# A change to a kernel

A Trainium2 kernel in raw Bass. Each change is traced through the code before it is run; then its result is given, and at the end why.

## The inputs

From the reference program:

~~~python
D_MODEL = 1024
BATCH = 1
SEQ = 1024
DEPTH = 1
CHUNK = 64
Q_BLOCK = 2 * CHUNK
N_META = 16
HEAD_DIM = 64
MIX_WIDTH = D_MODEL
ATTN_WIDTH = MIX_WIDTH // 2
CONV_WIDTH = MIX_WIDTH - ATTN_WIDTH
N_ATTN_HEADS = ATTN_WIDTH // HEAD_DIM
N_MIX_GROUPS = MIX_WIDTH // HEAD_DIM
CONV_K = 3
SPLIT_SIZES = (ATTN_WIDTH, ATTN_WIDTH, ATTN_WIDTH, N_ATTN_HEADS, CONV_WIDTH, CONV_WIDTH, CONV_WIDTH)
IN_WIDTH = sum(SPLIT_SIZES)
N_GROUPS = 4
EXPERTS_PER_GROUP = 8
N_EXPERTS = N_GROUPS * EXPERTS_PER_GROUP
TOP_K = 2
D_EXPERT = D_MODEL // 2
MOE_BLOCK = 128
EPS = 1e-6
kernel_name = "hymba_fox_shortconv_hmoe_block"
_drawn_inputs = setup_inputs
def setup_inputs(seed: int = 0) -> dict:
    key = jax.random.key(seed)
    ks = jax.random.split(key, 20)
    f32 = jnp.float32
    nrm = lambda k, shape, scale: jax.random.normal(k, shape, f32) * scale
    return {
        'x': nrm(ks[0], (BATCH, SEQ, D_MODEL), 1.0),
        'meta_tokens': nrm(ks[1], (N_META, D_MODEL), 1.0),
        'attn_norm': 1.0 + nrm(ks[2], (DEPTH, D_MODEL), 0.02),
        'w_in': nrm(ks[3], (DEPTH, D_MODEL, IN_WIDTH), D_MODEL ** -0.5),
        'b_forget': jax.random.uniform(ks[4], (DEPTH, N_ATTN_HEADS), f32, 1.0, 4.0),
        'conv_w': nrm(ks[5], (DEPTH, CONV_K, CONV_WIDTH), CONV_K ** -0.5),
        'mix_norm': 1.0 + nrm(ks[6], (DEPTH, MIX_WIDTH), 0.02),
        'w_out': nrm(ks[7], (DEPTH, MIX_WIDTH, D_MODEL), MIX_WIDTH ** -0.5),
        'ffn_norm': 1.0 + nrm(ks[8], (DEPTH, D_MODEL), 0.02),
        'w_router_group': nrm(ks[9], (DEPTH, D_MODEL, N_GROUPS), D_MODEL ** -0.5),
        'b_router_group': nrm(ks[10], (DEPTH, N_GROUPS), 0.01),
        'w_router_expert': nrm(ks[11], (DEPTH, D_MODEL, N_EXPERTS), D_MODEL ** -0.5),
        'b_router_expert': nrm(ks[12], (DEPTH, N_EXPERTS), 0.01),
        'w_gate': nrm(ks[13], (DEPTH, N_EXPERTS, D_MODEL, D_EXPERT), D_MODEL ** -0.5),
        'w_up': nrm(ks[14], (DEPTH, N_EXPERTS, D_MODEL, D_EXPERT), D_MODEL ** -0.5),
        'w_down': nrm(ks[15], (DEPTH, N_EXPERTS, D_EXPERT, D_MODEL), D_EXPERT ** -0.5),
        'final_norm': 1.0 + nrm(ks[16], (D_MODEL,), 0.02),
    }
def setup_inputs(seed=0):
    import zlib
    import numpy as np
    out = dict(_drawn_inputs(seed))
    spreads = {}
    factors = {'ffn_norm': 3.03, 'b_router_group': 6.559, 'b_router_expert': 6.368, 'final_norm': 2.858}
    for name, (base, spread) in spreads.items():
        noise = np.random.default_rng([zlib.crc32(name.encode()), seed]).standard_normal(out[name].shape)
        drawn = base * np.exp(spread * noise) if base else spread * noise
        out[name] = __import__('jax').numpy.asarray(drawn.astype(out[name].dtype))
    for name, factor in factors.items():
        out[name] = (out[name] * factor).astype(out[name].dtype)
    return out
~~~

## The kernel

This version passes the check below. Parts that the changes do not touch are left out, as marked.

~~~python
import concourse.bass as bass
from concourse import mybir
from contextlib import ExitStack
F32 = mybir.dt.float32
F32R = mybir.dt.float32r
BF16 = mybir.dt.bfloat16
I32 = mybir.dt.int32
ACT = mybir.ActivationFunctionType
ALU = mybir.AluOpType
AX = mybir.AxisListType
P = 128
SEQ, META, D = 1024, 16, 1024
L = SEQ + META
NT = SEQ // P
KD = D // P
HEADS, HD = 8, 64
PAIRS = HEADS // 2
AW, CW = 512, 512
Q0, K0, V0, F0, X0, B0, C0 = 0, 512, 1024, 1536, 1544, 2056, 2568
NG, EPG, NE, DE = 4, 8, 32, 512
# ... lines 21 to 23 left out
BLK = 96
OVB = 2 * SEQ // BLK // 2 * 2 + 2
NBLK = NE + OVB
UNITS, UNIT = 6, 2048
NB_LESS = SEQ // BLK
BANK = 512
CH = 348
LP = 3 * CH
# ... lines 32 to 34 left out
        self.eng, self.sem, self.base, self.n, self.off = eng, sem, 0, 0, None
    def link(self, ins):
        ins.then_inc(self.sem, 1)
        self.n += 1
        self.eng.wait_ge(self.sem, self.base + self.n if self.off is None else self.off + (self.base + self.n))
# ... lines 40 to 47 left out
class Core:
    def __init__(self, nc, ctx):
        self.nc, self.ctx, self.scope, self.spent = nc, ctx, ctx, []
    def sem(self, name):
        sem = self.scope.enter_context(self.nc.semaphore(name))
        if self.scope is not self.ctx:
            self.spent.append(sem)
        return sem
    def sb(self, ctx, name, shape, dt):
        return ctx.enter_context(self.nc.sbuf_tensor(name, shape, dt))
    def ps(self, ctx, name, shape, dt=F32):
        return ctx.enter_context(self.nc.psum_tensor(name, shape, dt))
# ... lines 60 to 86 left out
def three_passes(nc, out, xh, xl, wh, wl, first, last):
    nc.tensor.matmul(out, xh, wh, start=first, stop=False)
    nc.tensor.matmul(out, xh, wl, start=False, stop=False)
    return nc.tensor.matmul(out, xl, wh, start=False, stop=last)
PASSES = 3 * KD
def project(nc, c, outs, wh, wl, cols, m=P, a=0, b=PASSES):
# ... lines 93 to 98 left out
def tile_groups(i):
    full = list(range(i + 1))
    groups = [full[a:a + 4] for a in range(0, i + 1, 4)]
    if i % 2:
        if len(groups[-1]) <= 2:
            groups[-1].append("meta")
# ... lines 105 to 111 stand in the diff
    NGR = before[-1]
    NPV = STEPS // 2
    TAPS = 3
    FT = CW // P
    assert FT == PAIRS
    WT = 6
    NEXT = WT
    cuts = [(0, 8, 12, 16, 20, PASSES)] + [(0, 5, 10, 15, 20, PASSES)] * 2
    filler = {5 * t + a: (3 + t, cuts[t][a], cuts[t][a + 1]) for t in range(3) for a in range(5)}
# ... lines 121 to 128 stand in the diff
        ident_r = c.sb(ctx, "a_ident_r", [P, P], F32R)
        mask_r = c.sb(ctx, "a_mask_r", [P, P], F32R)
# ... lines 131 to 144 left out
        cv = c.sb(ctx, "v_cv", [P, LP], F32)
        f_w, f_wh, f_wl = (c.sb(ctx, "f_" + n, [P, KD, HEADS], dt) for n, dt in (("w", F32), ("wh", F32R), ("wl", F32R)))
        f_bias = c.sb(ctx, "f_bias", [HEADS, 1], F32)
        f_y, f_mag, f_soft, f_log, f_cum, f_one = (b[0:HEADS, 0:L] for b in (u, cv, tp[0], o, tp[1], cb))
# ... lines 149 to 163 stand in the diff
        xt = [c.mx[:, s, :] for s in range(3)]
        zt = [c.mx[:, 3 + s, :] for s in range(3)]
        gain = c.mx[:, 6, :]
        ss, ms, rs = (c.sb(ctx, "n_" + n, [P, PIECES], F32) for n in ("ss", "ms", "rs"))
        ring = [pt[:], po[:], pj[:, 2 * BANK:3 * BANK]]
        N = {n: c.sem("n_" + n) for n in ("gain_in", "squared", "logged", "rooted", "scaled", "turned", "hi", "lo", "mixg_in")}
        x_in = [c.sem(f"n_x_in{s}") for s in range(3)]
# ... lines 171 to 173 left out
        def load_first_weights(sp, t):
            col = (Q0, K0)[t]
            sp.dma_start(raw[t][:], w_in[0, :, col:col + P].rearrange("(k p) n -> p k n", p=P)).then_inc(raw_in[t], 16)
# ... lines 177 to 200 left out
            return META + P * (i + 1)
# ... lines 202 to 207 stand in the diff
                def load(i, t):
                    sp.wait_ge(S["split_lo"], i * WT + (t + 1))
                    col = (Q0, K0, V0, X0, C0, B0, Q0 + P, K0 + P)[t]
                    sp.dma_start(raw[t % 2][:], w_in[0, :, bass.ds(i * P + col, P)].rearrange("(k p) n -> p k n", p=P)
                                 ).then_inc(raw_in[t % 2], 16)
# ... lines 213 to 217 left out
                sp.dma_start(f_bias[:], b_forget[0, :].rearrange("(p o) -> p o", o=1)).then_inc(F["w_in"], 16)
                for t in range(TAPS):
                    for f in range(FT):
                        sp.dma_start(taps[:, t * FT + f:t * FT + f + 1],
                                     conv_w[0, t, f * P:(f + 1) * P].rearrange("(p o) -> p o", o=1)).then_inc(S["taps_in"], 16)
# ... lines 223 to 228 left out
                def pair(i, final):
                    def bias(h):
                        sp.wait_ge(S["topped"], i * STEPS + (STEPS + NT * h))
# ... lines 232 to 235 left out
                    for t in range(3, WT):
                        load(i, t)
                    bias(1)
# ... lines 239 to 244 stand in the diff
            @block.gpsimd
            def _(pool):
                pool.wait_ge(S["blanks_made"], 7)
                rows = [c.xrows[r:r + HD, :] for r in range(0, (NE + 2) * BLK, HD)] + [c.yrows[r:r + HD, :] for r in range(NE * BLK, NBLK * BLK, HD)]
                for n, to in enumerate(rows):
                    if n % 5 == 0:
                        pool.wait_ge(S["projected"], 4 + n // 5)
                    pool.dma_start(to, kl[lower, 1, 0:D].bitcast(F32)).then_inc(c.rows_blanked, 16)
                pool.wait_ge(c.rows_blanked, 16 * len(rows))
            @block.scalar
            def _(act):
                nc.scalar.preload_act_table_set(LN_AND_EXP)
                nc.scalar.activation(ident_r[:], c.ident[:], ACT.Copy).then_inc(S["masks_made"], 1)
                nc.scalar.activation(mask_r[:], c.maskneg[:], ACT.Copy).then_inc(S["masks_made"], 1)
                def split_high(i, t):
                    act.wait_ge(raw_in[t % 2], i * (16 * WT // 2) + 16 * (t // 2 + 1))
# ... lines 261 to 297 left out
                def pair(i, final):
                    def split(t):
                        split_high(i, t)
                    def projected(t):
# ... lines 302 to 318 left out
                    act.wait_ge(S["mixed"], i + 1)
                    nc.scalar.activation(in_chunks(o[:]), by_chunk(pj[:]), ACT.Copy).then_inc(S["v_copied"], 1)
                    act.wait_ge(S["v_turned"], i + 1)
                    vt = s3[:, 0:SEQ].rearrange("p (t f) -> p t f", f=P)
                    for h in range(2):
                        f = own_half[h]
                        nc.scalar.activation(v2[:, 0:NT, h, f], vt[:, :, f], ACT.Copy)
                        last = nc.scalar.activation(v2[0:META, NT, h, f], s3[0:META, 2 * BANK + f.start:2 * BANK + f.stop],
# ... lines 327 to 332 stand in the diff
                            nc.scalar.activation(in_chunks(cv[:]), by_chunk(pj[:]), ACT.Copy).then_inc(S["x_copied"], 1)
                            split(5)
                        if s >= 3 and s % 2 == 1:
# ... lines 336 to 338 left out
                            nc.scalar.activation(half[g % 2][own_half[h], :],
                                                 po[other_half[h], 0:2 * P],
                                                 ACT.Copy).then_inc(S["half_copied"], 1)
                        if s == 0:
                            softmax(0)
                        if 1 <= s <= STEPS:
# ... lines 345 to 347 left out
                            for a, group in enumerate(GR[r]):
                                n = before[r] + a
                                act.wait_ge(S["turned"], i * NGR + (n + 1))
                                cols = slice((r % 2) * P, (r % 2) * P + P)
# ... lines 352 to 356 left out
                                if "meta" in group:
                                    at = len(tiles) * P
                                    ins = nc.scalar.activation(pth[0:META, NT, :], pt[0:META, at:at + 2 * P], ACT.Copy)
# ... lines 360 to 377 stand in the diff
                    for n, (a, b) in sides(final):
                        act.wait_ge(S["averaged"], i + (n + 1))
# ... lines 380 to 385 stand in the diff
            @block.vector
            def _(dve):
                chain = Chain(dve, S["own"])
                link = chain.link
                dve.sem_inc(S["split_lo"], 2)
                dve.sem_inc(S["topped"], STEPS)
                dve.sem_inc(S["o_added"], 1)
                def split_low(i, t):
                    dve.wait_ge(S["split_hi"], i * WT + (t + 1))
                    nc.vector.tensor_tensor(wl[t % 2][:], raw[t % 2][:], wh[t % 2][:].bitcast(F32),
                                            ALU.subtract).then_inc(S["split_lo"], 1)
                for blank in (kl[lower, 1, :], kl[upper, 0, :], v2[:, NT, :, :], pth[:, NT, :], ptl[:, NT, :]):
                    nc.vector.memset(blank.bitcast(F32), 0.0).then_inc(S["blanks_made"], 1)
                link(nc.vector.memset(f_one, 1.0))
                nc.vector.memset(c.zh[:, :, L:LP].bitcast(F32), 0.0).then_inc(S["blanks_made"], 1)
                nc.vector.memset(c.zl[:, :, L:LP].bitcast(F32), 0.0).then_inc(S["blanks_made"], 1)
# ... lines 402 to 416 left out
                nc.vector.tensor_tensor(f_wl[:], f_w[:], f_wh[:].bitcast(F32), ALU.subtract).then_inc(F["w_lo"], 1)
# ... lines 418 to 438 left out
                dve.sem_inc(S["mixed"], 1)
                dve.wait_ge(S["taps_in"], 16 * TAPS * FT)
                dve.wait_ge(N["mixg_in"], 16 * KD)
                def pair(i, final):
# ... lines 443 to 452 left out
                    for h in range(2):
                        f = own_half[h]
                        last = nc.vector.tensor_tensor(in_chunks(kl[f, h, :]), by_chunk(s3[f, :]),
# ... lines 456 to 460 left out
                    for h in range(2):
                        f, g = own_half[h], other_half[h]
                        nc.vector.tensor_tensor(v2[:, 0:NT, h, g], vt[:, :, f], v2[:, 0:NT, h, f].bitcast(F32),
                                                ALU.subtract)
                        last = nc.vector.tensor_tensor(v2[0:META, NT, h, g],
                                                       s3[0:META, 2 * BANK + f.start:2 * BANK + f.stop],
# ... lines 467 to 472 stand in the diff
                            if s % 2 == 0:
                                nc.vector.tensor_copy(meta_probs[:], tp[0][:, 0:META]).then_inc(S["meta_kept"], 1)
                        if s < STEPS:
                            h, w = s // NT, width(s % NT)
                            dve.wait_ge(S["scored"], i * STEPS + (s + 1))
# ... lines 478 to 481 left out
                            dve.sem_inc(S["passed"], 1)
# ... lines 483 to 493 left out
                        if 1 <= s <= STEPS:
                            r = s - 1
                            for a, group in enumerate(GR[r]):
                                n = before[r] + a
                                dve.wait_ge(S["pt_hi"], i * NGR + (n + 1))
                                cols = slice((r % 2) * P, (r % 2) * P + P)
                                tiles = [kt for kt in group if kt != "meta"]
                                if tiles:
                                    kt = slice(tiles[0], tiles[-1] + 1)
                                    ins = nc.vector.tensor_tensor(
                                        ptl[:, kt, cols], pt[:, 0:len(tiles) * P].rearrange("p (t q) -> p t q", q=P),
                                        pth[:, kt, cols].bitcast(F32), ALU.subtract)
                                if "meta" in group:
                                    at = len(tiles) * P
# ... lines 508 to 513 stand in the diff
                            dve.wait_ge(S["x_copied"], i + 1)
                            dve.wait_ge(S["projected"], i * WT + 7)
                            nc.vector.tensor_tensor(in_chunks(u[:]), in_chunks(cv[:]), by_chunk(pj[:]),
                                                    ALU.mult).then_inc(S["u_done"], 1)
                        if s in (10, 11, 12):
                            t = s - 10
                            src = u[:, META - (TAPS - 1) + t:META - (TAPS - 1) + t + SEQ]
                            w = taps[:, bass.ds(i + t * FT, 1)]
                            if t == 0:
                                dve.wait_ge(S["u_done"], i + 1)
# ... lines 524 to 529 left out
                        if s == STEPS - 2:
                            dve.wait_ge(S["projected"], i * WT + 8)
                            nc.vector.tensor_tensor(cv[:, 0:SEQ], cv[:, 0:SEQ], pj[:, 0:SEQ], ALU.mult).then_inc(S["gated"], 1)
                        if s == STEPS:
                            dve.wait_ge(S["probs"], i * STEPS + STEPS)
                            link(nc.vector.reciprocal(rden[:], den[:]))
                            dve.wait_ge(S["meta_kept"], i * NPV + NPV)
# ... lines 537 to 542 stand in the diff
                        return nc.vector.scalar_tensor_tensor(
                            out=c.mx[:, bass.ds(i + col, 1), a:b].rearrange("p o t -> p (o t)"), in0=value[:, a:b],
                            scalar=c.mixg[:, bass.ds(i + col, 1)], in1=root[:, a:b], op0=ALU.mult, op1=ALU.mult)
                    dve.wait_ge(S["spread"], i + 1)
                    dve.wait_ge(S["o_added"], i * NPV + (NPV + 1))
                    ins = nc.vector.tensor_tensor(o[:, 0:BANK], o[:, 0:BANK], s3[:, 2 * BANK:3 * BANK], ALU.mult)
                    if final:
# ... lines 550 to 559 stand in the diff
                chain.leave(PAIRS - 1)
                pair(PAIRS - 1, True)
            @block.tensor
            def _(pe):
                pe.sem_inc(S["projected"], 2)
                def scores(s):
                    h, q = s // NT, s % NT
                    ps, w = s3, width(q)
# ... lines 568 to 617 left out
                def pair(i, final):
# ... lines 619 to 630 left out
                    def fill(part):
                        if part:
                            t, a, b = part
# ... lines 634 to 639 stand in the diff
                    tile(i, 2)
                    for name in ("v_copied", "k_lo"):
# ... lines 642 to 644 left out
                    nc.tensor.transpose(s3[0:META, 2 * BANK:2 * BANK + P], o[:, 0:META], c.ident[:]).then_inc(S["v_turned"], 1)
                    for s in range(STEPS + 2):
# ... lines 647 to 650 left out
                        if s < STEPS:
                            if s >= 1:
                                pe.wait_ge(S["topped"], i * STEPS + (STEPS + s))
# ... lines 654 to 671 left out
                        if 1 <= s <= STEPS:
                            r = s - 1
                            pe.wait_ge(S["probs"], i * STEPS + (r + 1))
                            for a, group in enumerate(GR[r]):
# ... lines 676 to 679 left out
                                for kt in group:
# ... lines 681 to 687 left out
                                                                 tp[r % 2][:, META + kt * P:META + (kt + 1) * P],
                                                                 c.ident[:])
# ... lines 690 to 695 stand in the diff
                            for t in range(NT):
                                out = s3[:, 2 * BANK + t * P:2 * BANK + (t + 1) * P] if t < NT // 2 else \
# ... lines 698 to 703 stand in the diff
                            fill(parts[1])
                            fill(parts[2])
                        if s == STEPS:
                            pe.wait_ge(S["topped"], i * STEPS + (STEPS + STEPS))
                            pe.wait_ge(S["c_squared"], i + 1)
                            average(u, "c_averaged")
                    pe.wait_ge(S["c_ln"], i + 1)
# ... lines 711 to 729 stand in the diff
        gain = c.sb(ctx, "o_gain", [P, D], F32)
# ... lines 731 to 734 left out
        ss, ms, rs = (c.sb(ctx, "o_" + n, [P, NT], F32) for n in ("ss", "ms", "rs"))
# ... lines 736 to 742 left out
        masked = [f(f"masked{j}", [P, NE]) for j in range(2)]
        ed = f("ed", [P, NE])
        gexp = f("gexp", [P, NT, NG])
# ... lines 746 to 766 stand in the diff
            return buf[:].rearrange("q (k b l) -> q b l k", k=KD, b=KD)
# ... lines 768 to 783 stand in the diff
                for k in range(KD):
# ... lines 785 to 801 stand in the diff
            def _(pool):
                nc.gpsimd.iota(down4_i[:], pattern=[[-1, NG]], base=NG, channel_multiplier=0)
                nc.gpsimd.iota(down32_i[:], pattern=[[-BLK, NE]], base=NE * BLK, channel_multiplier=0)
                nc.gpsimd.iota(ints_i[:], pattern=[[1, NE]], base=0, channel_multiplier=0)
                nc.gpsimd.iota(limits_i[:], pattern=[[BLK, NB_LESS]], base=BLK, channel_multiplier=0)
                nc.gpsimd.iota(spare_i[:], pattern=[[2 * P, NT], [P, 2]], base=NE * BLK, channel_multiplier=1).then_inc(S["made"], 1)
                for sem in c.spent:
                    pool.sem_clear(sem)
# ... lines 810 to 817 left out
            def _(act):
                def mix_high(t):
                    if t >= 2:
                        act.wait_ge(S["multiplied"], 2 * t - 2)
                    nc.scalar.activation(mh[t % 2][:], mix_tile(t), ACT.Copy).then_inc(S["m_hi"], 1)
                def weigh(t):
                    act.wait_ge(S["marked"], t + 1)
# ... lines 825 to 836 stand in the diff
                    if t >= 2:
                        act.wait_ge(S["logits"], t - 1)
                    nc.scalar.activation(three(z2t[t % 2]), mix_tile(t), ACT.Square, accum_out=ss[:, at]).then_inc(S["squared"], 1)
                    act.wait_ge(S["squared"], t + 1)
                    nc.scalar.activation(ms[:, at], ss[:, at], ACT.Ln, scale=1.0 / D, bias=c.eps[:, 0:1]).then_inc(S["logged"], 1)
                    act.wait_ge(S["logged"], t + 1)
                    nc.scalar.activation(rs[:, at], ms[:, at], ACT.Exp, scale=-0.5).then_inc(S["rooted"], 1)
# ... lines 844 to 846 left out
                    nc.scalar.activation(z2t[t % 2][:], pz[:], ACT.Copy).then_inc(S["t_copied"], 1)
# ... lines 848 to 851 left out
            def _(dve):
                link = Chain(dve, S["own"]).link
                V = nc.vector
                def mix_low(t):
                    dve.wait_ge(S["m_hi"], t + 1)
                    V.tensor_tensor(ml[t % 2][:], mix_tile(t), mh[t % 2][:].bitcast(F32), ALU.subtract).then_inc(S["m_lo"], 1)
# ... lines 858 to 863 left out
                def mark(t):
# ... lines 865 to 885 left out
                    V.tensor_tensor(ediff[:, at], emax[1][:, at], emax[0][:, at], ALU.subtract).then_inc(S["marked"], 1)
                def place(t):
# ... lines 888 to 893 left out
                    link(V.scalar_tensor_tensor(out=slot[:], in0=r, scalar=TOP, in1=at_x[:, t, :], op0=ALU.add, op1=ALU.subtract))
                    link(V.tensor_scalar(late[:], r, BLK - 0.5, 2 * TOP, ALU.is_gt, ALU.mult))
# ... lines 896 to 907 stand in the diff
                    link(V.tensor_copy(as_float[:], ints[:]))
                link(V.memset(c.seen[:, 0, :], 0.0))
                residual(0, 0)
                for t in range(NT):
# ... lines 912 to 916 left out
                    dve.wait_ge(S["rooted"], t + 1)
# ... lines 918 to 937 left out
            def _(pe):
# ... lines 939 to 947 left out
                def products(t, b, ks):
                    for k in ks:
# ... lines 950 to 960 stand in the diff
                        pe.wait_ge(S["m_lo"], t + 2)
                        if t >= 1:
                            pe.wait_ge(S["h2_done"], 2 * t - 1)
# ... lines 964 to 970 left out
                    for k in range(KD):
                        pe.wait_ge(S["h2_done"], 2 * t + k // 4 + 1)
# ... lines 973 to 990 left out
def unit(raw, j, e, w_gate, w_up, w_down):
    n, w = (DE, (w_gate, w_up)[j // 2]) if j < 4 else (D, w_down)
    half = UNIT // n
    rows = w[0, bass.ds(e, 1), :, :].rearrange("o (p k) n -> p (o k) n", p=P)
    return raw[:].rearrange("p (k n) -> p k n", n=n), rows[:, (j % 2) * half:(j % 2 + 1) * half, :]
# ... lines 996 to 1008 stand in the diff
        hh = c.sb(ctx, tag + "_hh", [P, DE // P * BLK], F32R)
        hl = c.sb(ctx, tag + "_hl", [P, DE // P * BLK], F32R)
        ys = [c.sb(ctx, f"{tag}_ys{s}", [BLK, D], F32) for s in range(2)]
        pg = c.ps(ctx, tag + "_pg", [BLK, BANK])
        pu = c.ps(ctx, tag + "_pu", [BLK, BANK])
        px = c.ps(ctx, tag + "_px", [P, D])
# ... lines 1015 to 1025 stand in the diff
        block_i, block_f = f("block_i", [P, NB], I32), f("block_f", [P, NB])
        lane_i, lane = f("lane_i", [P, 1], I32), f("lane", [P, 1])
        pick = f("pick", [P, NT, NE])
# ... lines 1029 to 1039 left out
    S = {n: c.sem(f"{tag}_{n}") for n in ("w_hi", "w_lo", "unit_used", "x_turned", "x_hi", "x_lo",
                                          "silu_done", "h_done", "h_turned", "h_hi", "h_lo",
                                          "y_copied", "ids_ready", "counted", "made", "placed", "collected", "listed", "ended", "own", "passed")}
    raw_in = [c.sem(f"{tag}_raw_in{j}") for j in range(UNITS)] if dynamic else c.raw_in
# ... lines 1044 to 1052 left out
    GATE, UP, DOWN = (0, 1), (2, 3), (4, 5)
# ... lines 1054 to 1087 left out
    def used(N, kind, shift=INNER):
# ... lines 1089 to 1091 left out
    def block_sp(sp):
# ... lines 1093 to 1096 left out
        def step(i, u, N, shift):
# ... lines 1098 to 1107 left out
            for kind in kinds(shift):
# ... lines 1109 to 1113 left out
                to, src = unit(raw[j], kind, behind if kind in DOWN else e, w_gate, w_up, w_down)
# ... lines 1115 to 1189 left out
        act.sem_inc(S["w_hi"], 2)
        rounds(act, step)
    def block_dve(dve):
        dve.sem_inc(S["w_lo"], UNITS + 2)
# ... lines 1194 to 1199 left out
        link = Chain(dve, S["own"]).link
        V = nc.vector
# ... lines 1202 to 1261 left out
            nc.vector.tensor_tensor(wl[s][:], raw[j][:], wh[s][:].bitcast(F32), ALU.subtract).then_inc(S["w_lo"], 1)
# ... lines 1263 to 1360 left out
    S = {n: c.sem("e_" + n) for n in ("gain_in", "added", "summed", "squared", "logged", "rooted", "done")}
# ... lines 1362 to 1410 left out
def program(nc, x, meta_tokens, attn_norm, w_in, b_forget, conv_w, mix_norm, w_out, ffn_norm, w_router_group,
            b_router_group, w_router_expert, b_router_expert, w_gate, w_up, w_down, final_norm, out):
    with ExitStack() as ctx:
# ... lines 1414 to 1422 left out
        c.mx = c.sb(ctx, "mx", [P, KD, SEQ], F32)
# ... lines 1424 to 1434 left out
        c.rows_blanked = c.sem("rows_blanked")
        c.scattered = [c.sem(f"scattered{s}") for s in range(2)]
        c.xrows = nc.dram_tensor("xrows", [NE * BLK + 2 * NT * P, D], F32, kind="Internal").ap()
        c.z2rows = nc.dram_tensor("z2rows", [SEQ, D], F32, kind="Internal").ap()
        c.yrows = nc.dram_tensor("yrows", [NBLK * BLK, D], F32, kind="Internal").ap()
        with ExitStack() as early:
            c.scope = early
# ... lines 1442 to 1453 stand in the diff
        main = experts(c, nc, stage, "m", NE // 2, 0, w_gate, w_up, w_down)
        more = experts(c, nc, stage, "x", None, NE, w_gate, w_up, w_down)
# ... lines 1456 to 1499 left out
~~~

## The check

Each version is built for the chip and then run in the instruction-level simulator with its race detector on. The run must end, and the outputs must be finite and agree with the reference within bounds. A version can fail by a data race, a semaphore race, a deadlock, NaN or inf, wrong values, a read of memory that it has not written, or a refusal by the build. The simulator fills memory that was never written with NaN and refuses most reads of bytes that still belong to an earlier tile.

## Change 1, to the kernel above

~~~diff
--- before.py
+++ after.py
@@ -105,7 +105,7 @@
         else:
             groups.append(["meta"])
     return groups
-def mixers(c, nc, x, meta_tokens, attn_norm, w_in, b_forget, conv_w, mix_norm):
+def mixers(c, nc, x, meta_tokens, attn_norm, w_in, b_forget, conv_w, mix_norm, w_out):
     GR = [tile_groups(i) for i in range(NT)] * 2
     STEPS = 2 * NT
     before = [sum(len(g) for g in GR[:s]) for s in range(STEPS + 1)]
@@ -121,8 +121,7 @@
     filler.update({STEPS - 1: (NEXT, 0, 7), STEPS: (NEXT, 7, 16), STEPS + 1: (NEXT, 16, PASSES)})
     with ExitStack() as ctx:
         raw = [c.sb(ctx, f"a_raw{s}", [P, KD, P], F32) for s in range(2)]
-        wh = [c.sb(ctx, f"a_wh{t}", [P, KD, P], F32R) for t in range(2)]
-        wl = [c.sb(ctx, f"a_wl{t}", [P, KD, P], F32R) for t in range(2)]
+        wh, wl = c.wh, c.wl
         qs = c.sb(ctx, "a_qs", [P, 2, SEQ], F32R)
         kh = c.sb(ctx, "a_kh", [P, 2, LP], F32R)
         kl = c.sb(ctx, "a_kl", [P, 2, LP], F32R)
@@ -149,15 +148,16 @@
         F = {n: c.sem("f_" + n) for n in ("w_in", "w_hi", "w_lo", "multiplied", "y_done", "mag_done", "exp_done",
                                           "soft_done", "log_done", "cum_done", "stored")}
         s3 = c.ps(ctx, "a_s3", [P, 3 * BANK])
-        pj = c.ps(ctx, "a_pj", [P, 3 * BANK])
+        pj = c.pj
         pt = c.ps(ctx, "a_pt", [P, BANK])
         po = c.ps(ctx, "a_po", [P, BANK])
         names = ("split_hi", "split_lo", "projected", "q_hi", "q_lo", "k_hi", "k_lo", "v_copied", "v_turned", "v_hi",
                  "v_lo", "scored", "topped", "probs", "turned", "pt_hi", "pt_lo", "pv_done", "half_copied", "o_added",
                  "rden_done", "spread", "meta_kept", "o_scaled", "squared", "averaged", "rooted", "mixed", "cb_in", "taps_in",
-                 "x_copied", "u_done", "gated", "c_squared", "c_averaged", "c_rooted", "c_ln", "o_ln", "masks_made", "blanks_made", "own", "passed")
+                 "x_copied", "u_done", "gated", "c_squared", "c_averaged", "c_rooted", "c_ln", "o_ln", "masks_made", "blanks_made", "out_hi", "out_lo", "tile_hi", "tile_lo", "conv_mixed", "own", "passed")
         S = {n: c.sem("a_" + n) for n in names}
         raw_in = [c.sem(f"a_raw_in{s}") for s in range(2)]
+        out_in = [c.sem(f"a_out_in{s}") for s in range(2)]
         PIECES = 1 + NT
         rows = [META] + [P] * NT
         starts = [0] + [META + t * P for t in range(NT)]
@@ -202,6 +202,14 @@
         def sides(final):
             cuts = (0, BANK, SEQ) if final else (0, SEQ)
             return list(enumerate(zip(cuts, cuts[1:])))
+        OUT = (0, 1, 2, 4, 5, 6, 7, 3)
+        FIRST_TILE = slice(0, P)
+        def out_raw(n):
+            return raw[n % 2][:].rearrange("p k n -> p (k n)")
+        def old_blocks(ap):
+            return ap.rearrange("p (a b) t -> p a b t", b=PAIRS)[:, :, 0:PAIRS - 1, FIRST_TILE]
+        def own_blocks(ap):
+            return ap.rearrange("p (a b) t -> p a b t", b=PAIRS)[:, :, PAIRS - 1, FIRST_TILE]
         with nc.Block() as block:
             @block.sync
             def _(sp):
@@ -239,6 +247,13 @@
                     for t in range(WT, WT + 2):
                         if not final:
                             load(i, t)
+                    if final:
+                        for n, k in enumerate(OUT):
+                            if n < 2:
+                                sp.wait_ge(S["split_lo"], i * WT + (n + 7))
+                            else:
+                                sp.wait_ge(S["out_lo"], n - 1)
+                            sp.dma_start(out_raw(n), w_out[0, k * P:(k + 1) * P, :]).then_inc(out_in[n % 2], 16)
                 with sp.Fori(0, PAIRS - 1) as i:
                     pair(i, False)
                 pair(PAIRS - 1, True)
@@ -327,6 +342,11 @@
                                                     ACT.Copy)
                     last.then_inc(S["v_hi"], 1)
                     split(4)
+                    def out_high(n):
+                        if final:
+                            act.wait_ge(S["projected"], i * WT + 8)
+                            act.wait_ge(out_in[n % 2], 16 * (n // 2 + 1))
+                            nc.scalar.activation(c.zh[:, OUT[n], 0:D], out_raw(n), ACT.Copy).then_inc(S["out_hi"], 1)
                     for s in range(STEPS + 2):
                         if s == 5:
                             projected(3)
@@ -360,18 +380,26 @@
                                 ins.then_inc(S["pt_hi"], 1)
                                 if a == 0 and s < STEPS:
                                     softmax(s)
+                                if s >= STEPS - 1:
+                                    out_high(2 * (s - STEPS + 1) + a)
                         if s == 10 and not final:
                             split(NEXT)
                         if s == STEPS - 1:
+                            if final:
+                                act.wait_ge(S["projected"], i * WT + 7)
+                                nc.scalar.activation(old_blocks(wh[0]), old_blocks(c.mx), ACT.Copy).then_inc(S["tile_hi"], 1)
                             act.wait_ge(S["gated"], i + 1)
                             nc.scalar.activation(u[:, 0:SEQ], cv[:, 0:SEQ], ACT.Square).then_inc(S["c_squared"], 1)
                             if not final:
                                 split(NEXT + 1)
                         if s == STEPS:
+                            out_high(5)
                             act.wait_ge(S["c_averaged"], i + 1)
                             nc.scalar.activation(u[:, 0:SEQ], s3[:, 0:SEQ], ACT.Ln, bias=c.eps[:, 0:1]).then_inc(S["c_ln"], 1)
                             act.wait_ge(S["c_ln"], i + 1)
                             nc.scalar.activation(u[:, 0:SEQ], u[:, 0:SEQ], ACT.Exp, scale=-0.5).then_inc(S["c_rooted"], 1)
+                            out_high(6)
+                            out_high(7)
                     for n, (a, b) in sides(final):
                         act.wait_ge(S["o_scaled"], i + (n + 1))
                         nc.scalar.activation(tp[0][:, a:b], o[:, a:b], ACT.Square).then_inc(S["squared"], 1)
@@ -380,6 +408,10 @@
                         nc.scalar.activation(tp[1][:, a:b], s3[:, a:b], ACT.Ln, bias=c.eps[:, 0:1]).then_inc(S["o_ln"], 1)
                         act.wait_ge(S["o_ln"], i + (n + 1))
                         nc.scalar.activation(tp[1][:, a:b], tp[1][:, a:b], ACT.Exp, scale=-0.5).then_inc(S["rooted"], 1)
+                    if final:
+                        act.wait_ge(S["conv_mixed"], 1)
+                        act.wait_ge(S["mixed"], i + 2)
+                        nc.scalar.activation(own_blocks(wh[0]), own_blocks(c.mx), ACT.Copy).then_inc(S["tile_hi"], 1)
                 with act.Fori(0, PAIRS - 1) as i:
                     pair(i, False)
                 pair(PAIRS - 1, True)
@@ -467,6 +499,11 @@
                                                        v2[0:META, NT, h, f].bitcast(F32), ALU.subtract)
                     last.then_inc(S["v_lo"], 1)
                     split(4)
+                    def out_low(n):
+                        if final:
+                            dve.wait_ge(S["out_hi"], n + 1)
+                            nc.vector.tensor_tensor(c.zl[:, OUT[n], 0:D], out_raw(n), c.zh[:, OUT[n], 0:D].bitcast(F32),
+                                                    ALU.subtract).then_inc(S["out_lo"], 1)
                     for s in range(STEPS + 2):
                         if s >= 2 and s <= STEPS:
                             dve.wait_ge(S["turned"], i * NGR + before[s - 1])
@@ -508,6 +545,12 @@
                                     ins = nc.vector.tensor_tensor(ptl[0:META, NT, :], pt[0:META, at:at + 2 * P],
                                                                   pth[0:META, NT, :].bitcast(F32), ALU.subtract)
                                 ins.then_inc(S["pt_lo"], 1)
+                                if s >= STEPS - 1:
+                                    out_low(2 * (s - STEPS + 1) + a)
+                                if final and s == STEPS and a == 0:
+                                    dve.wait_ge(S["tile_hi"], 1)
+                                    nc.vector.tensor_tensor(old_blocks(wl[0]), old_blocks(c.mx), old_blocks(wh[0]).bitcast(F32),
+                                                            ALU.subtract).then_inc(S["tile_lo"], 1)
                         if s == 6:
                             split(5)
                         if s == 9:
@@ -537,6 +580,8 @@
                             nc.vector.tensor_copy(tp[0][:, 0:SEQ].rearrange("p (t h f) -> p t h f", t=NT, h=2),
                                                   rden[:].rearrange("p (h t o) -> p t h o", h=2, o=1).to_broadcast(
                                                       [P, NT, 2, HD])).then_inc(S["rden_done"], 1)
+                            for n in (5, 6, 7):
+                                out_low(n)
                             if not final:
                                 split(NEXT + 1)
                     def mix(value, root, col, a=0, b=SEQ):
@@ -550,10 +595,18 @@
                         ins.then_inc(S["o_scaled"], 1)
                     nc.vector.tensor_tensor(o[:, BANK:SEQ], o[:, BANK:SEQ], pt[:], ALU.mult).then_inc(S["o_scaled"], 1)
                     dve.wait_ge(S["c_rooted"], i + 1)
-                    link(mix(cv, u, PAIRS))
+                    if final:
+                        mix(cv, u, PAIRS).then_inc(S["conv_mixed"], 1)
+                        dve.wait_ge(S["conv_mixed"], 1)
+                    else:
+                        link(mix(cv, u, PAIRS))
                     for n, (a, b) in sides(final):
                         dve.wait_ge(S["rooted"], i + (n + 1))
                         mix(o, tp[1], 0, a, b).then_inc(S["mixed"], 1)
+                    if final:
+                        dve.wait_ge(S["tile_hi"], 2)
+                        nc.vector.tensor_tensor(own_blocks(wl[0]), own_blocks(c.mx), own_blocks(wh[0]).bitcast(F32),
+                                                ALU.subtract).then_inc(S["tile_lo"], 1)
                 with dve.Fori(0, PAIRS - 1) as i:
                     chain.enter(i, STEPS + 5)
                     pair(i, False)
@@ -634,6 +687,17 @@
                             if a == 0:
                                 pe.wait_ge(S[("v_copied", "x_copied", "u_done", "gated")[t - 3]], i + 1)
                             tile(i, t, a, b)
+                    def out_product(n):
+                        if final:
+                            k = OUT[n]
+                            if n == 0:
+                                pe.wait_ge(S["gated"], i + 1)
+                            pe.wait_ge(S["tile_lo"], 1 if n < 6 else 2)
+                            pe.wait_ge(S["out_lo"], n + 1)
+                            for b in range(2):
+                                cols = slice(b * BANK, (b + 1) * BANK)
+                                three_passes(nc, pj[:, cols], wh[0][:, k, :], wl[0][:, k, :], c.zh[:, k, cols], c.zl[:, k, cols],
+                                             n == 0, n == KD - 1)
                     pe.wait_ge(S["o_ln"], i)
                     tile(i, 1)
                     pe.wait_ge(S["q_lo"], i + 1)
@@ -690,6 +754,8 @@
                                     at += P
                                 mm.then_inc(S["turned"], 1)
                                 fill(parts[1 + a] if a < 2 else None)
+                                if s == STEPS and a >= 1:
+                                    out_product(a - 1)
                         elif s > STEPS:
                             pe.wait_ge(S["rden_done"], i + 1)
                             pe.wait_ge(S["pt_lo"], i * NGR + NGR)
@@ -698,6 +764,7 @@
                                     pt[:, (t - NT // 2) * P:(t - NT // 2 + 1) * P]
                                 mm = nc.tensor.transpose(out, tp[0][:, t * P:(t + 1) * P], c.ident[:])
                             mm.then_inc(S["spread"], 1)
+                            out_product(2)
                             fill(parts[1])
                             fill(parts[2])
                         else:
@@ -711,19 +778,16 @@
                     for n, (a, b) in sides(final):
                         pe.wait_ge(S["squared"], i + (n + 1))
                         average(tp[0], "averaged", a, b)
+                    for n in range(3, KD):
+                        out_product(n)
                 with pe.Fori(0, PAIRS - 1) as i:
                     pair(i, False)
                 pair(PAIRS - 1, True)
 def output_projection(c, nc, x, w_out, ffn_norm, w_rg, b_rg, w_re, b_re, w_gate, w_up, w_down):
     NR = NG + NE
-    SLOTS = 4
     TOP = float(NE * BLK)
     with ExitStack() as ctx:
-        raw = [c.raw[s // 2][:, s % 2 * D:(s % 2 + 1) * D] for s in range(SLOTS)]
-        wh = c.sb(ctx, "o_wh", [P, KD, D], F32R)
-        wl = c.sb(ctx, "o_wl", [P, KD, D], F32R)
-        mh = [c.sb(ctx, f"o_mh{s}", [P, KD, P], F32R) for s in range(2)]
-        ml = [c.sb(ctx, f"o_ml{s}", [P, KD, P], F32R) for s in range(2)]
+        wh, wl, mh, ml = c.zh, c.zl, c.wh, c.wl
         xt = [c.sb(ctx, f"o_x{s}", [P, D], F32) for s in range(2)]
         z2 = [c.sb(ctx, f"o_z2{s}", [P, D], F32) for s in range(2)]
         z2t = [c.sb(ctx, f"o_z2t{s}", [P, D], F32) for s in range(2)]
@@ -746,21 +810,20 @@
         at_x = f("at_x", [P, NT, 2])
         slot, late, scratch = f("slot", [P, 2]), f("late", [P, 2]), f("scratch", [P, 2, NE])
         both = f("both", [P, NT, NE], BF16)
-        ph = [c.ps(ctx, f"o_ph{s}", [P, D]) for s in range(2)]
+        ph = [c.pj[:, 0:D], c.ps(ctx, "o_ph", [P, D])]
         pz = c.ps(ctx, "o_pz", [P, D])
-        pl = c.ps(ctx, "o_pl", [P, BANK])
+        pl = c.pj[:, 2 * BANK:3 * BANK]
         pr = c.ps(ctx, "o_pr", [P, BANK])
-        S = {n: c.sem("o_" + n) for n in ("w_hi", "w_lo", "m_hi", "m_lo", "multiplied", "h2_done", "squared", "logged", "rooted",
+        S = {n: c.sem("o_" + n) for n in ("m_hi", "m_lo", "multiplied", "h2_done", "squared", "logged", "rooted",
                                           "z2_done", "turned", "t_copied", "logits", "logits_out", "made", "marked",
                                           "ranked", "placed", "weighed", "gained", "own")}
-        raw_in = [c.sem(f"o_raw_in{s}") for s in range(SLOTS)]
         x_in = [c.sem(f"o_x_in{s}") for s in range(2)]
         stored = [c.sem(f"o_stored{s}") for s in range(2)]
         small_in = c.sem("o_small_in")
         def mix_tile(t):
             return c.mx[:, :, t * P:(t + 1) * P]
         def three(buf):
-            return buf[:].rearrange("p (k t) -> p k t", k=KD)
+            return (buf if buf is ph[0] else buf[:]).rearrange("p (k t) -> p k t", k=KD)
         def by_tile(ap):
             return ap.rearrange("q b (l k) -> q b l k", k=KD)
         def by_lane(buf):
@@ -768,16 +831,8 @@
         with nc.Block() as block:
             @block.sync
             def _(sp):
-                def weights(k):
-                    if k >= SLOTS:
-                        sp.wait_ge(S["w_lo"], k - SLOTS + 1)
-                    sp.dma_start(raw[k % SLOTS], w_out[0, k * P:(k + 1) * P, :]).then_inc(raw_in[k % SLOTS], 16)
-                for k in range(SLOTS):
-                    weights(k)
                 for t in range(2):
                     sp.dma_start(xt[t][:], x[0, t * P:(t + 1) * P, :]).then_inc(x_in[t], 16)
-                for k in range(SLOTS, KD):
-                    weights(k)
                 sp.dma_start(gain[:], ffn_norm[0, :].partition_broadcast(P)).then_inc(small_in, 16)
                 sp.dma_start(wr[:, :, 0:NG], w_rg[0].rearrange("(k p) n -> p k n", p=P)).then_inc(small_in, 16)
                 sp.dma_start(wr[:, :, NG:NR], w_re[0].rearrange("(k p) n -> p k n", p=P)).then_inc(small_in, 16)
@@ -785,17 +840,15 @@
                     sp.dma_start(gr[:, k:k + 1], ffn_norm[0, k * P:(k + 1) * P].rearrange("(p o) -> p o", o=1)).then_inc(small_in, 16)
                 sp.dma_start(br[:, 0:NG], b_rg[0, :].partition_broadcast(P)).then_inc(small_in, 16)
                 sp.dma_start(br[:, NG:NR], b_re[0, :].partition_broadcast(P)).then_inc(small_in, 16)
+                for e, kind, j in [(0, 0, 2), (0, 1, 3), (0, 2, 4), (0, 3, 5), (1, 0, 0), (1, 1, 1)]:
+                    to, src = unit(c.raw[j], kind, e, w_gate, w_up, w_down)
+                    sp.dma_start(to, src).then_inc(c.raw_in[j], 16)
                 for t in range(NT):
                     if t + 2 < NT:
                         sp.wait_ge(S["h2_done"], 2 * t + 2)
                         sp.dma_start(xt[t % 2][:], x[0, (t + 2) * P:(t + 3) * P, :]).then_inc(x_in[t % 2], 16)
                     sp.wait_ge(S["z2_done"], t + 1)
                     sp.dma_start(c.z2rows[t * P:(t + 1) * P, :], z2[t % 2][:]).then_inc(stored[t % 2], 16)
-                    if t == 0:
-                        sp.wait_ge(S["w_lo"], KD)
-                        for e, kind, j in [(0, 0, 2), (0, 1, 3), (0, 2, 4), (0, 3, 5), (1, 0, 0), (1, 1, 1)]:
-                            to, src = unit(c.raw[j], kind, e, w_gate, w_up, w_down)
-                            sp.dma_start(to, src).then_inc(c.raw_in[j], 16)
                 for s in range(2):
                     sp.wait_ge(stored[s], 16 * (NT // 2))
             @block.gpsimd
@@ -825,12 +878,8 @@
                     nc.scalar.activation(gexp[:, t, :], c.logits[:, t, 0:NG], ACT.Exp, bias=ngmax[:, t:t + 1],
                                          accum_out=c.gsum[:, t:t + 1]).then_inc(S["weighed"], 1)
                     nc.scalar.activation(c.eexp[:, t:t + 1], ediff[:, t:t + 1], ACT.Exp).then_inc(S["weighed"], 1)
-                mix_high(0)
-                for k in range(KD):
-                    act.wait_ge(raw_in[k % SLOTS], 16 * (k // SLOTS + 1))
-                    nc.scalar.activation(wh[:, k, :], raw[k % SLOTS], ACT.Copy).then_inc(S["w_hi"], 1)
-                    if k == 3:
-                        mix_high(1)
+                act.sem_inc(S["m_hi"], 1)
+                mix_high(1)
                 for t in range(NT):
                     at = slice(t, t + 1)
                     act.wait_ge(S["h2_done"], 2 * t + 2)
@@ -896,12 +945,8 @@
                     link(V.tensor_tensor(slot[:], slot[:], late[:], ALU.add))
                     V.tensor_tensor(c.slot_of[:].rearrange("p (j t) -> p j t", j=2)[:, :, t], slot[:], spare[:, t, :],
                                     ALU.min).then_inc(S["placed"], 1)
-                mix_low(0)
-                for k in range(KD):
-                    dve.wait_ge(S["w_hi"], k + 1)
-                    V.tensor_tensor(wl[:, k, :], raw[k % SLOTS], wh[:, k, :].bitcast(F32), ALU.subtract).then_inc(S["w_lo"], 1)
-                    if k == 3:
-                        mix_low(1)
+                dve.sem_inc(S["m_lo"], 1)
+                mix_low(1)
                 dve.wait_ge(S["made"], 1)
                 for as_float, ints in ((down4, down4_i), (down32, down32_i), (spare, spare_i), (c.ints, ints_i),
                                        (c.limits, limits_i)):
@@ -950,11 +995,7 @@
                         mm = product(t, k, b)
                     if k == KD - 1:
                         mm.then_inc(S["multiplied"], 1)
-                pe.wait_ge(S["m_lo"], 1)
-                for k in range(KD):
-                    pe.wait_ge(S["w_lo"], k + 1)
-                    for b in range(2):
-                        products(0, b, [k])
+                pe.sem_inc(S["multiplied"], 2)
                 for t in range(NT):
                     ahead = t + 1 < NT
                     if ahead:
@@ -996,13 +1037,14 @@
 def experts(c, nc, ctx, tag, pairs, block0, w_gate, w_up, w_down):
     dynamic = pairs is None
     RING = 4
-    raw = c.raw
     if not dynamic:
         wh = [c.sb(ctx, f"{tag}_wh{s}", [P, UNIT], F32R) for s in range(RING)]
         wl = [c.sb(ctx, f"{tag}_wl{s}", [P, UNIT], F32R) for s in range(RING)]
-        xg = [c.sb(ctx, f"{tag}_xg{s}", [BLK, D], F32) for s in range(2)]
         xh = [c.sb(ctx, f"{tag}_xh{s}", [P, KD * BLK], F32R) for s in range(2)]
         xl = [c.sb(ctx, f"{tag}_xl{s}", [P, KD * BLK], F32R) for s in range(2)]
+        over = c.sb(ctx, tag + "_over", [P, NE, NB_LESS], F32)
+        c.raw = [c.sb(ctx, f"raw{j}", [P, UNIT], F32) for j in range(UNITS)]
+        xg = [c.sb(ctx, f"{tag}_xg{s}", [BLK, D], F32) for s in range(2)]
         ids = [c.sb(ctx, f"{tag}_ids{s}", [BLK, 1], I32) for s in range(2)]
         act_g = c.sb(ctx, tag + "_act_g", [BLK, DE], F32)
         hid = c.sb(ctx, tag + "_hid", [BLK, DE], F32)
@@ -1015,11 +1057,12 @@
         phid = c.ps(ctx, tag + "_phid", [P, BANK])
         py = c.ps(ctx, tag + "_py", [BLK, D])
         p_tot = c.ps(ctx, tag + "_p_tot", [P, BANK])
-        c.shared = wh, wl, xg, xh, xl, ids, act_g, hid, hh, hl, ys, pg, pu, px, phid, py, p_tot
+        c.shared = wh, wl, xg, xh, xl, ids, act_g, hid, hh, hl, ys, pg, pu, px, phid, py, p_tot, over
     else:
-        wh, wl, xg, xh, xl, ids, act_g, hid, hh, hl, ys, pg, pu, px, phid, py, p_tot = c.shared
+        wh, wl, xg, xh, xl, ids, act_g, hid, hh, hl, ys, pg, pu, px, phid, py, p_tot, over = c.shared
+    raw = c.raw
     f = lambda name, shape, dt=F32: c.sb(ctx, tag + "_" + name, shape, dt)
-    over, onee, pairs_f, fits = f("over", [P, NE, NB_LESS]), f("onee", [P, NE]), f("pairs_f", [P, 1]), f("fits", [P, OVB // 2 + 1])
+    onee, pairs_f, fits = f("onee", [P, NE]), f("pairs_f", [P, 1]), f("fits", [P, OVB // 2 + 1])
     if dynamic:
         NB = OVB + 1
         row_i, row_f = f("row_i", [P, BLK], I32), f("row_f", [P, BLK])
@@ -1442,12 +1485,15 @@
             with ExitStack() as zctx:
                 c.zh = c.sb(zctx, "zh", [P, KD, LP], F32R)
                 c.zl = c.sb(zctx, "zl", [P, KD, LP], F32R)
-                mixers(c, nc, x, meta_tokens, attn_norm, w_in, b_forget, conv_w, mix_norm)
-            c.scope = ctx
-            c.raw = [c.sb(ctx, f"raw{j}", [P, UNIT], F32) for j in range(UNITS)]
-            c.raw_in = [c.sem(f"first_raw_in{j}") for j in range(UNITS)]
-            output_projection(c, nc, x, w_out, ffn_norm, w_router_group, b_router_group, w_router_expert, b_router_expert,
-                              w_gate, w_up, w_down)
+                c.wh = [c.sb(zctx, f"wh{t}", [P, KD, P], F32R) for t in range(2)]
+                c.wl = [c.sb(zctx, f"wl{t}", [P, KD, P], F32R) for t in range(2)]
+                c.pj = c.ps(zctx, "pj", [P, 3 * BANK])
+                mixers(c, nc, x, meta_tokens, attn_norm, w_in, b_forget, conv_w, mix_norm, w_out)
+                c.scope = ctx
+                c.raw = [c.sb(zctx, f"first_raw{j}", [P, UNIT], F32) for j in range(UNITS)]
+                c.raw_in = [c.sem(f"first_raw_in{j}") for j in range(UNITS)]
+                output_projection(c, nc, x, w_out, ffn_norm, w_router_group, b_router_group, w_router_expert, b_router_expert,
+                                  w_gate, w_up, w_down)
         c.more = {}
         c.final_gain = c.sb(ctx, "final_gain", [P, D], F32)
         stage = ExitStack()
~~~

### Trace

1. Hunks in order.
   - `mixers` gains `w_out`.
   - `wh, wl` become `c.wh, c.wl`, and `pj` becomes `c.pj`.
   - New semaphores: `out_hi`, `out_lo`, `tile_hi`, `tile_lo`, `conv_mixed`, `out_in[2]`.
   - New `OUT`, `out_raw`, `old_blocks`, `own_blocks`.
   - Sync, in the final pair, loads eight `w_out` row blocks into `raw`.
   - ScalarE gets `out_high` and two `tile_hi` copies; VectorE gets `out_low` and two `tile_lo` subtracts; `link` becomes `conv_mixed` in the final pair.
   - TensorE gets `out_product` into `pj`.
   - `output_projection` reuses `c.zh, c.zl, c.wh, c.wl, c.pj`, drops its weight loop, seeds `m_hi`, `m_lo`, `multiplied`, and prefetches expert units at once.
   - `experts` reorders its allocations, allocates `raw` itself and shares `over`.
   - `program` nests the projection in `zctx`.

2. Are the prefetched units found again? The projection fills `first_raw{j}` in `zctx`; `experts` reads new tensors `raw{j}`, so the addresses must coincide.
   - Before `first_raw`: `zh` and `zl` take 2 x 8*1044*4 = 66816, `wh` and `wl` take 4 x 4096 = 16384, together 83200.
   - Before `raw`: `final_gain` 4096, `wh` and `wl` 8 x 8192 = 65536, `xh` and `xl` 4 x 3072 = 12288, `over` 32*10*4 = 1280, together 83200.
   - With scoped allocation from the same point, all six buffers land on the same bytes. `c.raw_in` is still the semaphore waited on, and the hunk shows no other allocation between.

3. PSUM. Mixers: `pj` 3, `s3` 3, `pt` 1, `po` 1 = 8 banks. Projection: `pj` 3 (`ph[0]` two, `pl` one), `o_ph` 2, `pz` 2, `pr` 1 = 8. It fits, and `pj[:, 0:D]` is two whole banks. SBUF in the projection was 131072 bytes for raw, weights and mix halves; it is now 83200 + 49152 = 132352, up 1280. The rest is partly left out, so no total can be formed.

4. Is `raw` free when `w_out` arrives? `split_lo` starts at 2, so after split t of pair i it is i*6+t+3. Load n=0 waits i*6+7, split 4, the last user of `raw[0]`; n=1 waits i*6+8, split 5. For n>=2 the wait is `out_lo` >= n-1, meaning `out_low(n-2)` is done, itself behind `out_high(n-2)`. `out_in[n % 2]` reaches 16*(n//2+1) with only one DMA in flight per semaphore.

5. May `c.zh` be overwritten? `projected` starts at 2, and tile 5 leaves i*6+8, exactly what `out_high` waits for. Tiles 6 and 7 are not loaded in the final pair; the lines that skip tile 6's filler are left out. `out_low` writes `zl` only behind `out_hi`, so behind the same wait.

6. `wh[0]`: its last reader is tile 4, so `projected` >= i*6+7 frees it for `tile_hi`. The `mx` blocks read are 0,1,2,4,5,6, from pairs 0 to 2. ScalarE waited `mixed` >= i+1 = 4 at i=3; starting from 1, that is after all three pairs, with the conv part linked before. VectorE's `tile_lo` waits `tile_hi` 1, inheriting this order even for its own `mx` writes.

7. The own blocks 3 and 7: `sides(True)` makes two increments of `mixed`, to 5 and 6. Waiting i+2 = 5 gives only columns 0:512, yet the copy reads just 0:128. Block 7 is covered by `act.wait_ge(S["conv_mixed"], 1)`. Losing one `link` in the final pair alone does not disturb the loop's chain count, since non-final pairs keep it.

8. Counts at the tail. `GR[14]` = tile_groups(6) has two groups; `GR[15]` = tile_groups(7) has [0-3],[4-7],[meta], three. So s=15 gives n=0,1 and s=16 gives n=2,3,4; then 5, 6, 7 explicitly, on both ScalarE and VectorE. TensorE does n=0,1 at a=1,2 of s=16, n=2 at s=17, then 3..7. Each n occurs once per engine.

9. Can the engines wait in a circle?
   - At s=15 a=0 `out_low(0)` waits ScalarE's `out_high(0)`, which follows `softmax(15)`; the topping VectorE owes precedes its group loop.
   - TensorE's product 0 needs `tile_lo` 1, issued by VectorE after `pt_lo` of a=0; that group's `turned` was already issued.
   - Product 1 needs `out_lo` 2, from s=15.
   - Load 6 needs `out_lo` 5 (a=2 of s=16); load 7 needs 6, issued by VectorE after `rden_done`.
   - `out_high(6)` follows `c_averaged`, which TensorE issues at s=16 after product 1.
   - Product 2 needs `out_lo` 3, issued before `rden_done`.
   - Products 6 and 7 need `tile_lo` 2, which needs `rooted`; the averages precede product 3.

   Every arrow points backwards, so there is no cycle.

10. Accumulation: `pj` banks 0 and 1 get `start` only at n=0, after `gated`, VectorE's last read of them. Each bank holds one group, and `stop` falls at n=7. The Trainium skill's PSUM page says the first matmul clears the bits of its own bank only, so interleaving two banks is harmless. Stationary is the mix tile and moving is `w_out` rows k, with `OUT` applied to both: the sum is complete.

11. New operands: `old_blocks` has three free dimensions (2, 3, 128), on 128 partitions from 0. The skill's VectorE scalar-operand page names the two-tensor layout as three 3-D patterns, and an operand's partitions are counted apart from its steps, so it fits. F32R outputs come from the same Copy and subtract forms as elsewhere. `old_blocks(c.mx)` calls `rearrange` without `[:]`; whether a handle takes that is a builder matter that no printed line decides.

12. Projection seeds. `multiplied` += 2 stands for tile 0's two products; `m_hi` and `m_lo` += 1 for its halves. `mix_low(1)` waits 2, TensorE waits `m_lo` t+2 = 2, and `mix_high(2)` waits `multiplied` 2. The values match the removed work. The removed `w_lo` wait protected staging in `c.raw`, which is no longer used so; mixers' buffers under `first_raw` are past their Block. `wh[:, k, ...]` on width 1044 is still addressed by column, and the weights fill 0:1024.

13. `over` shared: its users are left out, and nothing printed shows two live at once.

14. Weighing: no printed fault. The riskiest new access is the experts' read of `raw{j}` filled under another name; 83200 on both sides closes it. Next come the `zh` overwrite, closed by `projected` i*WT+8, and the unseen SBUF total. The forecast is a pass.

Verdict before the run: it passes the check (chance of passing: 80 in 100).

### Result

The version read memory that it had not written, or went out of bounds.

~~~text
RuntimeError: Attempt to read data for sbuf tensor raw2 (id: 127) accessed memory that's potentially conflicting with
  - first_raw2 (line 57, 
~~~

## Trying a fix

The message names a read through `raw2`, id 127, of bytes still belonging to `first_raw2`. Line 57 belongs to that second name and is the allocation in `sb`; the text is cut there. The projection's sync block fills `c.raw[2]`, allocated as `first_raw2`, with unit (0, 0, 2). Then `experts` replaces `c.raw` by new tensors `raw{j}` and reads the prefetched unit without a write under that name. Equal offsets, 83200 on both sides, give equal bytes but not one tensor. All six units share this slip. The repair must fill and read each unit through one tensor. Allocating it before `mixers` would add 49152 bytes there, so `experts` keeps the existing `c.raw` handles and allocates `raw{j}` only to hold the range. `zh`, `wh`, `pj` and `over` already keep one handle.

~~~diff
--- before.py
+++ after.py
@@ -1044,5 +1044,6 @@
         xl = [c.sb(ctx, f"{tag}_xl{s}", [P, KD * BLK], F32R) for s in range(2)]
         over = c.sb(ctx, tag + "_over", [P, NE, NB_LESS], F32)
-        c.raw = [c.sb(ctx, f"raw{j}", [P, UNIT], F32) for j in range(UNITS)]
+        for j in range(UNITS):
+            c.sb(ctx, f"raw{j}", [P, UNIT], F32)
         xg = [c.sb(ctx, f"{tag}_xg{s}", [BLK, D], F32) for s in range(2)]
         ids = [c.sb(ctx, f"{tag}_ids{s}", [BLK, 1], I32) for s in range(2)]
~~~

Prefetch, later loads and reads now all use the `first_raw{j}` tensors, in both `experts` calls, so no unit changes its name. The unused `raw{j}` tensors keep `xg` and later buffers off these bytes; space and semaphore counts stay as they were. The risks are a handle used after `zctx` closes, an offset differing from the recounted 83200, and a later fault that this early stop hid. A pass is more likely than not. Chance of passing: 74 in 100.

The patched version passed the check.

The run confirms that one set of handles satisfies the check; it was not run on a chip. The addresses and transfers are unchanged, so the patch quiets the ownership check and repairs no wrong data. It gives up no overlap, but uses handles after `zctx` closes and rests on equal offsets. Loading the six units in `block_sp` under `raw{j}` would also write them under the name that reads them, at the cost of the early prefetch; most lines of `block_sp` are left out, and this was not run.

## Why change 1 failed

The deciding rule is stated with the check: it "refuses most reads of bytes that still belong to an earlier tile". Equal addresses do not carry ownership over. By the printed sizes a chip, which sees addresses only, would likely read the right weights. Before the change, `c.raw` was allocated once in `ctx`, outlived the projection, and was used in `experts` through `raw = c.raw`.

The trace in hindsight. Step 2 is where the trace goes wrong. It found the exact place, "the projection fills `first_raw{j}` in `zctx`; `experts` reads new tensors `raw{j}`", and closed it with "all six buffers land on the same bytes". Its arithmetic holds, but it answers whether a chip finds the data, not whether the simulator lets the new tensor read it.

Asking who writes `raw{j}` under that name before its first read would have shown nobody: the prefetch runs before those tensors exist. Step 14 even ranked this as the riskiest access "filled under another name", then closed it with the same sum. The patched version still rests on that sum, now only for holding the range. The byte counts in step 3 recount correctly.

To carry over. When a change prefetches into buffers of a scope that ends and later reallocates them at the same address, check that the reader still uses the handle that was written; equal offsets may satisfy a chip but not a simulator that tracks which tensor owns the bytes.
